# A change to a kernel

A Trainium2 kernel in Tile. Each change is traced through the code before it is run; then its result is given, and at the end why.

## The inputs

From the reference program:

~~~python
D_MODEL = 1024
BATCH = 1
SEQ = 1024
DEPTH = 1
N_MEM = 256
A_HEADS = 4
A_HEAD_DIM = 64
A_V_DIM = 2 * A_HEAD_DIM
B_GROUPS = ((128, 1), (512, 4), (2048, 16))
B_HEADS_PER_GROUP = 4
B_HEAD_DIM = 128
C_HEADS = 4
C_HEAD_DIM = 128
N_BRANCHES = 3
BRANCH_WIDTH = 512
D_FF = -(-8 * D_MODEL // (3 * 256)) * 256
Q_BLOCK = 128
EPS = 1e-6
ALIBI_MAX_BIAS = 8.0
A_QK_COLS = A_HEADS * 2 * A_HEAD_DIM
A_V_COLS = A_HEADS * A_V_DIM
B_COLS = len(B_GROUPS) * B_HEADS_PER_GROUP * B_HEAD_DIM
C_Q_COLS = C_HEADS * C_HEAD_DIM
IN_SIZES = (A_QK_COLS, A_QK_COLS, A_V_COLS, B_COLS, B_COLS, B_COLS, C_Q_COLS)
D_IN = sum(IN_SIZES)
kernel_name = 'gated_hybrid_diff_dilated_memory_block'
_drawn_inputs = setup_inputs
def setup_inputs(seed: int = 0) -> dict:
    key = jax.random.key(seed)
    ks = jax.random.split(key, 32)
    L = DEPTH
    def nrm(k, shape, fan_in):
        return jax.random.normal(k, shape, jnp.float32) * fan_in ** -0.5
    def gain(k, shape):
        return 1.0 + 0.02 * jax.random.normal(k, shape, jnp.float32)
    def small(k, shape, scale):
        return scale * jax.random.normal(k, shape, jnp.float32)
    return {
        'x': jax.random.normal(ks[0], (BATCH, SEQ, D_MODEL), jnp.float32),
        'mem': jax.random.normal(ks[1], (BATCH, N_MEM, D_MODEL), jnp.float32),
        'norm_mix': gain(ks[2], (L, D_MODEL)),
        'w_in': nrm(ks[3], (L, D_MODEL, D_IN), D_MODEL),
        'w_gate': nrm(ks[4], (L, D_MODEL, N_BRANCHES * D_MODEL), D_MODEL),
        'b_gate': small(ks[5], (L, N_BRANCHES * D_MODEL), 0.02),
        'a_q_norm': gain(ks[6], (L, A_HEAD_DIM)),
        'a_k_norm': gain(ks[7], (L, A_HEAD_DIM)),
        'a_lambda_q1': small(ks[8], (L, A_HEAD_DIM), 0.1),
        'a_lambda_k1': small(ks[9], (L, A_HEAD_DIM), 0.1),
        'a_lambda_q2': small(ks[10], (L, A_HEAD_DIM), 0.1),
        'a_lambda_k2': small(ks[11], (L, A_HEAD_DIM), 0.1),
        'a_subln': gain(ks[12], (L, A_V_DIM)),
        'b_q_norm': gain(ks[13], (L, B_HEAD_DIM)),
        'b_k_norm': gain(ks[14], (L, B_HEAD_DIM)),
        'mem_norm': gain(ks[15], (L, D_MODEL)),
        'w_mem_kv': nrm(ks[16], (L, D_MODEL, 2 * C_HEADS * C_HEAD_DIM), D_MODEL),
        'c_q_norm': gain(ks[17], (L, C_HEAD_DIM)),
        'c_k_norm': gain(ks[18], (L, C_HEAD_DIM)),
        'w_branch': nrm(ks[19], (L, N_BRANCHES, BRANCH_WIDTH, D_MODEL), BRANCH_WIDTH),
        'w_out': nrm(ks[20], (L, D_MODEL, D_MODEL), D_MODEL),
        'norm_ffn': gain(ks[21], (L, D_MODEL)),
        'w_ffn_gate': nrm(ks[22], (L, D_MODEL, D_FF), D_MODEL),
        'w_ffn_up': nrm(ks[23], (L, D_MODEL, D_FF), D_MODEL),
        'w_ffn_down': nrm(ks[24], (L, D_FF, D_MODEL), D_FF),
    }
def setup_inputs(seed=0):
    import zlib
    import numpy as np
    out = dict(_drawn_inputs(seed))
    spreads = {}
    factors = {'norm_mix': 3.427,
     'b_gate': 8.0,
     'a_q_norm': 6.006,
     'a_k_norm': 6.427,
     'a_lambda_k1': 8.0,
     'a_lambda_q2': 8.0,
     'a_subln': 6.875,
     'b_q_norm': 8.0,
     'b_k_norm': 8.0,
     'mem_norm': 8.0,
     'c_q_norm': 8.0,
     'c_k_norm': 8.0,
     'norm_ffn': 3.985}
    for name, (base, spread) in spreads.items():
        noise = np.random.default_rng([zlib.crc32(name.encode()), seed]).standard_normal(out[name].shape)
        drawn = base * np.exp(spread * noise) if base else spread * noise
        out[name] = __import__('jax').numpy.asarray(drawn.astype(out[name].dtype))
    for name, factor in factors.items():
        out[name] = (out[name] * factor).astype(out[name].dtype)
    return out
~~~

## The kernel

This version passes the check below. Parts that the changes do not touch are left out, as marked.

~~~python
import math
from functools import partial
from contextlib import ExitStack
import concourse.bass as bass
import concourse.tile as tile
from concourse import mybir
from concourse.masks import make_identity
from concourse._compat import with_exitstack
F32 = mybir.dt.float32
F32R = mybir.dt.float32r
F16 = mybir.dt.float16
I32 = mybir.dt.int32
AF = mybir.ActivationFunctionType
ALU = mybir.AluOpType
AX = mybir.AxisListType
PSUM = bass.MemoryType.PSUM
DRAM = bass.MemoryType.DRAM
P = 128
D = 1024
T = 1024
KT = D // P
NMEM = 256
AH = 4
BH = 4
DFF = 2816
NF = DFF // P
EPS = 1e-6
LAMBDA_INIT = 0.8 - 0.6
BIG = 1e30
A4 = 20
EV_BUFS = {"g": 5, "s": 4, "c": 2, "ws": 2}
EARLY = 3
NG = 12
C_FIRST, C_STEP, A_FIRST, A_STEP, B_FIRST, B_STEP = 2, 0.375, 18, 1.0, 52, 1.64
C_LAG, A_LAG, B_LAG, END_LAG = 1, 0, 8, 2
A_AHEAD = (0, 1, 1, 1, 1, 1, 0, 0)
JOBS_AHEAD = 2
X_ADD = "10011000 00000000"
X_LOW = "00110001 11101110"
KV_LOW = "1110 0000 0111 1011"
T_LOW = "1101 0101 0101 0101"
GATE_ADD = "11011"
T_ORDER = (("T1", (0, 1, 2, 3)), ("T3", (0, 1, 2)), ("T4", (0, 1, 2, 3)), ("T3", (3,)))
SLOPE_A = [2.0 ** (-8.0 * (i + 1) / AH) for i in range(AH)]
SLOPE_B = [2.0 ** (-8.0 * (i + 1) / 12) for i in range(12)]
UNITS = ([(h, 4 + h) for h in range(4)] + [(8, 9), (10, 11)] + [(12 + n, 24 + n) for n in range(12)]
         + [(36 + h, 40 + h) for h in range(4)] + [(44, 45), (46, 47)])
U_AQK, U_AV, U_BQK, U_BV = 0, 4, 6, 18
PK_NMIX, PK_NMEM, PK_NFFN, PK_BG = 0, 8, 16, 24
PK_AQ, PK_AK, PK_SUB, PK_BQ, PK_BK, PK_CQ, PK_CK = range(48, 55)
PK_LAM = 56
PK_COLS = PK_LAM + 4 * 64
@with_exitstack
def hybrid_block_kernel(ctx: ExitStack, tc: tile.TileContext, xT, memT, w_ab, w_cq, w_kv,
                        w_gate, w_br, w_out, w_fg, w_fu, w_fd, pk_d, strip_d, bias0_d, bias1_d, bias2_d, out):
    nc = tc.nc
    def pool(name, bufs=1, space=None, stack=ctx):
        kw = {} if space is None else {"space": space}
        if space is not DRAM:
            kw["reuse_waits"] = "tile"
        return stack.enter_context(tc.tile_pool(name=name, bufs=bufs, **kw))
    def rsqrt(tp, val, n, shape, names, bufs=None):
        z, t = (tp.tile(shape, F32, name=m, bufs=bufs) for m in names)
        nc.scalar.activation(t, val, AF.Ln, bias=cst[:, {64: 0, 128: 1, D: 3, 0: 4}[n]:][:, :1])
        nc.scalar.activation(z, t, AF.Exp, bias=cst[:, 2:3], scale=-0.5)
        nc.vector.tensor_mul(t, z, z)
        nc.vector.scalar_tensor_tensor(out=t, in0=val, scalar=n * EPS, in1=t, op0=ALU.add, op1=ALU.mult)
        nc.vector.scalar_tensor_tensor(out=z, in0=t, scalar=1.5, in1=z, op0=ALU.subtract, op1=ALU.mult, reverse0=True)
        return z
    nc.scalar.preload_act_table_set("natural_log_exp_and_others")
    dram = pool("dram", space=DRAM)
    V, G = nc.vector, nc.gpsimd
    spill = [dram.tile([P, 4, T], F32, name=f"spill{b}") for b in range(3)]
    const = pool("const")
    ident = const.tile([P, P], F32, name="ident")
    make_identity(nc, ident)
    pk = const.tile([P, PK_COLS], F32, name="pk")
    nc.sync.dma_start(out=pk, in_=pk_d)
    cst = const.tile([P, 5], F32, name="cst")
    for i, v in enumerate((64 * EPS, 128 * EPS, -0.5 * math.log(2.0), D * EPS, 0.0)):
        nc.vector.memset(cst[:, i:i + 1], v)
    ones = const.tile([P, P], F32, name="ones")
    nc.vector.memset(ones, 1.0)
    gk = const.tile([P, 8], F32, name="gk")
# ... lines 85 to 91 left out
    gx, gf = (const.tile([P, KT], F32, name=f"g{m}") for m in "xf")
    for g, col in ((gx, PK_NMIX), (gf, PK_NFFN)):
        nc.vector.tensor_scalar(out=g, in0=pk[:, col:col + KT], scalar1=(2.0 * D) ** 0.5, scalar2=None, op0=ALU.mult)
    lams = const.tile([P, 4], F32, name="lams")
    nlam = lams[:, 3:4]
    wp = pool("wp")
    mmp = pool("mmp", 2, PSUM)
    in_turn = tc.keep_in_program_order
    def load_pieces(src, nk, cols, engs=((nc.scalar.copy, nc.gpsimd),), then=None):
        kp = 512 // cols
        pieces = []
        for k0 in range(0, nk, 2 * kp):
            kn = min(2 * kp, nk - k0)
            raw = wp.tile([P, 1024], F32, name="raw", bufs=3)[:, :kn * cols]
            dma = nc.sync.dma_start(out=raw.rearrange("p (a b) -> p a b", b=cols), in_=src[:, k0:k0 + kn])
            if then:
                in_turn(dma)
                then.pop()()
            for k1 in range(0, kn, kp):
                w = min(kp, kn - k1) * cols
                r = raw[:, k1 * cols:k1 * cols + w]
                wh = wp.tile([P, 512], F32R, name="wh", bufs=8)[:, :w]
                wl = wp.tile([P, 512], F32R, name="wl", bufs=8)[:, :w]
                hi, lo = engs[len(pieces) % len(engs)]
                hi(wh, r)
                lo.tensor_sub(wl, r, wh.bitcast(F32))
                pieces.append((wh, wl))
        def at(k):
            i = (k % kp) * cols
            return [t[:, i:i + cols] for t in pieces[k // kp]]
        return at
    big = pool("big", 16)
    hT = [[big.tile([P, 2, 512], F32R, name="t4") for _ in range(KT)] for _ in range(2)]
    att = ctx.enter_context(ExitStack())
    banks = ExitStack()
    def bank_pools():
        return pool("spp", 3, PSUM, banks), pool("tpp", 2, PSUM, banks), pool("opp", 1, PSUM, banks)
    spp, tpp, opp = bank_pools()
    small = pool("small", 3, stack=att)
    def ps_tile(pl, name):
        return pl.tile([P, 512], F32, name=name)
    def project(lhs, pair, w):
        ps = ps_tile(mmp, "mm").rearrange("p (a b) -> p a b", a=2)
        for i in range(2):
            cols = slice((2 * pair + i) * P, (2 * pair + i + 1) * P)
            for kt in range(KT):
                wh, wl = w(kt)
                aH, aL = (lhs[kt][:, s, cols] for s in range(2))
                nc.tensor.matmul(ps[:, i], lhsT=aH, rhs=wh, start=kt == 0, stop=False)
                nc.tensor.matmul(ps[:, i], lhsT=aH, rhs=wl, start=False, stop=False)
                nc.tensor.matmul(ps[:, i], lhsT=aL, rhs=wh, start=False, stop=kt == KT - 1)
        return ps
    strict = [False]
    def pe(ins):
        return in_turn(ins) if strict[0] else ins
    def matmul(out_, l, r, start=True, stop=True):
        return pe(nc.tensor.matmul(out_, lhsT=l, rhs=r, start=start, stop=stop))
    def transpose(out_, in_):
        return pe(nc.tensor.transpose(out=out_, in_=in_, identity=ident))
    def accumulate(ps, w, r, start, stop):
        (wh, wl), (rh, rl) = w, r
        matmul(ps, wh, rh, start, False)
        matmul(ps, wh, rl, False, False)
        matmul(ps, wl, rh, False, stop)
    def product(ps, w, nk, rhs):
        for k in range(nk):
            accumulate(ps, w(k), rhs(k), k == 0, k == nk - 1)
        return ps
    low = [G]
    def half_products(bank, src, rs, nk):
        n = nk * P
        ps = bank()
        wh = wp.tile([P, 512], F32R, name="wh", bufs=8)[:, :n]
        wl = wp.tile([P, 512], F32R, name="wl", bufs=8)[:, :n]
        nc.scalar.copy(wh, src)
        low[0].tensor_sub(wl, src, wh.bitcast(F32))
        return product(ps, lambda k: [t[:, k * P:(k + 1) * P] for t in (wh, wl)], nk, lambda k: [rs[k][:, i] for i in range(2)])
    def halves(srcs, i, nk):
        raw = wp.tile([P, 1024], F32, name="raw", bufs=3)[:, :2 * nk * P].rearrange("p (a b) -> p a b", a=2)
        srcs(i, raw)
        return raw[:, 0], raw[:, 1]
    def first_block(bank, srcs, rs, nk, u2, c11):
        a11, a12 = halves(srcs, 0, nk)
        nc.scalar.copy(u2, half_products(bank, a11, rs["11"], nk))
        nc.vector.tensor_add(c11, half_products(bank, a12, rs["21"], nk), u2)
    def quad(bank, srcs, rs, nk, outs, sums, u2=None):
        (a11, a12), (a21, a22) = (halves(srcs, i, nk) for i in range(2))
        def prod(src, op):
            return half_products(bank, src, rs[op], nk)
# ... lines 181 to 188 left out
        nc.vector.tensor_sub(s2, a22, a11)
        nc.vector.tensor_add(u2, prod(s2, "T2"), u2)
        nc.vector.tensor_sub(a12, a12, s2)
        nc.vector.tensor_add(u3, prod(a11, "T3"), u2)
        nc.vector.tensor_add(a21, a21, a22)
        nc.vector.tensor_sub(c21, u3, prod(a22, "T4"))
        yield 1, 0, c21
        pc = prod(a21, "T1")
        nc.vector.tensor_add(u3, pc, u3)
        yield 1, 1, u3
# ... lines 199 to 201 left out
    def split(dst, src, eng):
        nc.scalar.copy(dst[:, 0], src)
        eng.tensor_sub(dst[:, 1], src, dst[:, 0].bitcast(F32))
    def pieces(w):
        return lambda i, dst: nc.sync.dma_start(out=dst.rearrange("p a (k m) -> p (a k) m", m=P), in_=w[i])
    def norm_rows(nat, n, width, eng=nc.gpsimd):
        nat = nat[:, :n]
        seg = 256 // width
        ss = small.tile([P, 16], F32, name="ss")[:, :n * seg]
        for i in range(0, n, 2):
            sq = natp.tile([P, 2, 256], F32, name="sq", bufs=1)
            nc.scalar.activation(sq, nat[:, i:i + 2], AF.Square)
            nc.vector.reduce_sum(ss[:, i * seg:(i + 2) * seg], sq.rearrange("p a (s b) -> p (a s) b", b=width), axis=AX.X)
        rs = rsqrt(small, ss, width, [P, n * seg], [f"n{n * seg}{m}" for m in "zw"])
        v = nat.rearrange("p a (s b) -> p (a s) b", b=width)
        eng.tensor_mul(v, v, rs[:, :, None].broadcast_to([P, n * seg, width]))
    def rows(n):
        return natp.tile([P, 4, 256], F32, name="nat")[:, :n]
    def store(d, c, nat):
        nc.sync.dma_start(out=d[c], in_=nat)
    def load_rows(pl, d, c):
        nat = pl.tile([P, 4, 256], F32, name="nat", bufs=2)
        nc.sync.dma_start(out=nat, in_=d[c])
        return nat
    def transposes(blocks):
        tp = ps_tile(tpp, "tp")
        for i, b in enumerate(blocks):
            transpose(tp[:, i * P:(i + 1) * P], b)
        return tp
    proj = [dram.tile([2, P, 4, 256], F32, name=f"proj{u}") for u in range(len(UNITS))]
    proj_c = [dram.tile([2, P, 4, 256], F32, name=f"projc{u}") for u in range(2)]
    hopd = {(x, k): dram.tile([P, 2, 512], F32, name=f"hop{x}{k}") for x in ("T1", "T3", "T4") for k in range(4)}
    ckd, cvd = (dram.tile([P, 1024], F32, name=f"c{x}d") for x in "kv")
    vd = [dram.tile([16, 64, P], F32, name=f"vd{h}") for h in range(BH)]
    kst = att.enter_context(ExitStack())
    natp = pool("natp", 5, stack=kst)
    kvp = pool("kvp", stack=kst)
    ckT = kvp.tile([P, 4, NMEM], F32, name="ckT")
    cV = kvp.tile([P, 2, 512], F32, name="cV")
# ... lines 241 to 247 left out
    with ExitStack() as pst:
        tq = pool("tq", 12, stack=pst)
        mT = []
        for k in range(KT // 2):
            t = tq.tile([P, 2, 512], F32R, name="t4")
            mT += [t[:, :, :NMEM], t[:, :, NMEM:]]
        st = pst.enter_context(ExitStack())
        xp = pool("xp", stack=st)
        XE, XL, KVE = ([[(V, G)[int(c)] for c in w] for w in p.split()] for p in (X_ADD, X_LOW, KV_LOW))
        def gained(dst, src, col):
            g = pk[:, col:col + 1]
            nc.scalar.activation(dst[:, 0], src, AF.Copy, scale=g)
            nc.vector.scalar_tensor_tensor(out=dst[:, 1], in0=src, scalar=g, in1=dst[:, 0].bitcast(F32),
                                           op0=ALU.mult, op1=ALU.subtract)
        def load_x(c):
            xs = [xp.tile([P, 2, 512], F32, name="xn", bufs=4) if i < 2 else tq.tile([P, 2, 512], F32, name="t4")
                  for i in range(4)]
            for i, t in enumerate(xs):
                in_turn(nc.sync.dma_start(out=t, in_=xT[i * 2 * P:(i + 1) * 2 * P, c * 512:(c + 1) * 512].rearrange("(a p) t -> p a t", p=P)))
            return [xs[k // 2][:, k % 2] for k in range(KT)]
        def scaled(c, xs):
            acc = xp.tile([P, 512], F32, name="xa")
            for k, x in enumerate(xs):
                sq = xp.tile([P, 512], F32, name="xs", bufs=3) if k else acc
# ... lines 272 to 281 left out
        def load_mem(i):
            in_turn(nc.sync.dma_start(out=ms[i], in_=memT[i * 4 * P:(i + 1) * 4 * P].rearrange("(a p) t -> p a t", p=P)))
            for k in range(4 * i, 4 * i + 4):
                gained(mT[k], ms[i][:, k % 4], PK_NMEM + k)
        load_mem(0)
        w0 = load_pieces(w_kv[0], KT, 256, [(nc.vector.tensor_copy, e) for e in KVE[0]], [partial(load_mem, 1), lambda: None])
        def mem_kv(u):
            ps = project(mT, 0, load_pieces(w_kv[u], KT, 256, [(nc.vector.tensor_copy, e) for e in KVE[u]]) if u else w0)
            dst = rows(2) if u < 2 else cV[:, :, (u - 2) * 256:(u - 1) * 256]
            for i in range(2):
                nc.scalar.activation(dst[:, i], ps[:, i], AF.Copy, scale=rm[:, i:i + 1])
            return dst
# ... lines 294 to 306 left out
        hs = [load_x(0)]
        ck.append(mem_kv(1))
        scaled(0, hs[0])
        hs.append(load_x(1))
        scaled(1, hs[1])
        hops = {"11": hT[0][:4], "21": hT[0][4:], "22": hT[1][4:], "T1": [], "T2": [], "T3": [], "T4": []}
        def hop(name, pl, ks=range(4)):
            for k in ks:
                x = diffs[name][k]
                t = pl.tile([P, 2, 512], F32R, name="t4")
                split(t, x, (V, G)[int(T_LOW.split()[int(name[1]) - 1][k])])
                hops[name].append(t)
        for u in range(2):
            norm_rows(ck[u], 2, 128, nc.vector)
# ... lines 321 to 326 left out
        for c in range(2):
# ... lines 328 to 333 left out
            if c == 0:
                diffs = {f"T{i}": [] for i in range(1, 5)}
                for k in range(4):
# ... lines 337 to 342 left out
                    V.tensor_sub(b22, t2s[:, k % 2], b21)
                    for x, t in (("T1", b11), ("T3", b12), ("T2", t2s[:, k % 2]), ("T4", b22)):
                        diffs[x].append(t)
                for x, ks in T_ORDER:
                    hop(x, tq, ks)
        hop("T2", big)
        st.close()
        lp = pool("lp", stack=pst)
        turn = [0]
        def bank1():
            turn[0] += 1
            pl, name = ((mmp, "mm"), (spp, "sp"), (spp, "sp"), (mmp, "mm"), (spp, "sp"), (opp, "op"))[turn[0] % 6]
            return ps_tile(pl, name)
        def project2(u):
            raws = []
            for i in range(4):
                pl, name = ((wp, "raw"), (lp, "rawp"))[i % 2]
                r = pl.tile([P, 1024], F32, name=name, bufs=3)
                nc.sync.dma_start(out=r.rearrange("p (a b) -> p a b", b=256),
                                  in_=w_ab[u + i // 2][:, 4 * (i % 2):4 * (i % 2) + 4])
                raws.append(r)
            a11, a12, a21, a22 = raws
            def put(src):
                ps = []
                for k in range(2):
                    wh = wp.tile([P, 512], F32R, name="wh", bufs=8)
                    wl = wp.tile([P, 512], F32R, name="wl", bufs=8)
                    r = src[:, k * 512:(k + 1) * 512]
                    nc.scalar.copy(wh, r)
                    nc.gpsimd.tensor_sub(wl, r, wh.bitcast(F32))
                    ps.append((wh, wl))
                return lambda k: [t[:, (k % 2) * 256:(k % 2 + 1) * 256] for t in ps[k // 2]]
            def prod(w, op):
                for j in range(2):
                    ps = bank1().rearrange("p (a b) -> p a b", a=2)
                    for i in range(2):
                        cols = slice((2 * j + i) * P, (2 * j + i + 1) * P)
                        for k in range(4):
                            wh, wl = w(k)
                            aH, aL = (hops[op][k][:, s, cols] for s in range(2))
                            nc.tensor.matmul(ps[:, i], lhsT=aH, rhs=wh, start=k == 0, stop=False)
                            nc.tensor.matmul(ps[:, i], lhsT=aH, rhs=wl, start=False, stop=False)
                            nc.tensor.matmul(ps[:, i], lhsT=aL, rhs=wh, start=False, stop=k == 3)
                    yield slice(2 * j, 2 * j + 2), ps
            s1, s2 = (lp.tile([P, 1024], F32, name="ws", bufs=3) for _ in range(2))
            us = [wp.tile([P, 2, 256], F32, name="eg", bufs=3) if i % 4 else lp.tile([P, 2, 256], F32, name="pu")
# ... lines 389 to 400 left out
            nc.vector.tensor_sub(s2, a12, s2)
            for j, ps in prod(w, "T2"):
                nc.vector.tensor_add(us[j.start // 2], ps, us[j.start // 2])
            c21 = rows(4)
            for j, ps in prod(put(a11), "T3"):
                nc.vector.tensor_add(c21[:, j], ps, us[j.start // 2])
            c12, c22 = rows(4), rows(4)
# ... lines 408 to 434 left out
    strip = ap.tile([P, 27 * 64], F16, name="strip")
    def load_queries_keys(h):
        return [load_rows(ap, proj[U_AQK + h], c) for c in range(2)]
    gates = [dram.tile([P, T], F32, name=f"gate{n}") for n in range(3 * KT)]
    gatep = [[dram.tile([P, 512], F32, name=f"gatep{q}{i}") for i in range(2)] for q in range(NG)]
    def left(src):
        wh = wp.tile([P, 512], F32R, name="wh", bufs=8)
        wl = wp.tile([P, 512], F32R, name="wl", bufs=8)
        nc.scalar.copy(wh, src)
        nc.gpsimd.tensor_sub(wl, src, wh.bitcast(F32))
        return lambda k: [t[:, k * P:(k + 1) * P] for t in (wh, wl)]
    def block(w, rhs):
        ps = bank_f()
        for k in range(4):
            if k:
                yield
            accumulate(ps, w(k), rhs(k), k == 0, k == 3)
        return ps
    def hop_block(w, op):
        return block(w, lambda k: [hops[op][k][:, i] for i in range(2)])
    def gate_ab(q):
        a, u = {}, []
        def prep_11():
            (a[11], a[12]), (a[21], a[22]) = (halves(pieces((w_gate[q], w_gate[q + NG])), i, 4) for i in range(2))
            gate_engs[0].tensor_add(a[21], a[21], a[22])
            gate_engs[1].tensor_sub(a[22], a[21], a[11])
            return left(a[11])
        def run_11(w):
            u.append(early_sum())
            nc.scalar.copy(u[0], (yield from hop_block(w, "11")))
        def run_21(w):
            c11 = early_sum()
            nc.vector.tensor_add(c11, (yield from hop_block(w, "21")), u[0])
            nc.sync.dma_start(out=gates[q][:, :512], in_=c11)
        def prep_t2():
            gate_engs[2].tensor_sub(a[12], a[12], a[22])
            return left(a[22])
        def run_t2(w):
            nc.vector.tensor_add(u[0], (yield from hop_block(w, "T2")), u[0])
            nc.sync.dma_start(out=gatep[q][0], in_=u[0])
        def run_22(w):
            c12 = early_sum()
            nc.vector.tensor_add(c12, (yield from hop_block(w, "22")), u[0])
            nc.sync.dma_start(out=gatep[q][1], in_=c12)
        return ((prep_11, run_11), (lambda: left(a[12]), run_21), (prep_t2, run_t2), (lambda: left(a[12]), run_22))
    def gate_cd(q):
        a, c = {}, {}
        def prep_t3():
            raw = wp.tile([P, 1024], F32, name="raw", bufs=3)
            a[11], c["u"] = raw[:, :512], raw[:, 512:]
            nc.sync.dma_start(out=a[11].rearrange("p (k m) -> p k m", m=P), in_=w_gate[q][:, :4])
            nc.sync.dma_start(out=c["u"], in_=gatep[q][0])
            a[21], a[22] = halves(pieces((w_gate[q], w_gate[q + NG])), 1, 4)
            gate_engs[3].tensor_sub(a[11], a[11], a[21])
            return left(a[11])
        def run_t3(w):
            c[12], c[22] = early_sum(), early_sum()
            nc.sync.dma_start(out=c[12], in_=gatep[q][1])
            nc.vector.tensor_add(c["u"], (yield from hop_block(w, "T3")), c["u"])
        def prep_t1():
            gate_engs[4].tensor_add(a[21], a[21], a[22])
            return left(a[21])
        def run_t1(w):
            ps = yield from hop_block(w, "T1")
            nc.vector.tensor_add(c[22], ps, c["u"])
            nc.vector.tensor_add(c[12], ps, c[12])
            nc.sync.dma_start(out=gates[q + NG][:, 512:], in_=c[22])
            nc.sync.dma_start(out=gates[q][:, 512:], in_=c[12])
        def run_t4(w):
            nc.vector.tensor_sub(c["u"], c["u"], (yield from hop_block(w, "T4")))
            nc.sync.dma_start(out=gates[q + NG][:, :512], in_=c["u"])
# ... lines 506 to 508 left out
    def early_sum():
        return wp.tile([P, 512], F32, name="eg", bufs=3)
    def reload(x):
        hops[x] = [big.tile([P, 2, 512], F32R, name="t4") for _ in range(4)]
        for k in range(4):
            nc.sync.dma_start(out=hops[x][k].bitcast(F32), in_=hopd[x, k])
    def jobs():
        for q in range(NG - 2):
            yield from gate_ab(q)
        two = [gate_ab(q) for q in range(NG - 2, NG)]
        yield from two[0][:2]
        yield from two[1][:2]
        yield lambda: [reload(x) for x in ("T3", "T1")], None
        yield from two[0][2:]
        yield from two[1][2:]
        yield lambda: reload("T4"), None
        for q in range(NG):
            yield from gate_cd(q)
    def blocks_in_turn(todo):
        ready = []
        def more(n):
            while len(ready) < n:
                job = next(todo, None)
                if job is None:
                    return
                got = job[0]()
                if job[1]:
                    ready.append((got, job[1]))
# ... lines 537 to 546 left out
    def some_blocks(share):
        while fill and done[0] < share:
            if next(fill[0], fill) is fill:
                fill.pop(0)
            else:
                done[0] += 1
    def some_gates(share, step=None, lag=0):
        if step is not None:
            steps.append(step)
        with ExitStack() as s_:
            if len(steps) > lag:
                s_.enter_context(tc.issue_after(steps[-1 - lag].ins))
            some_blocks(4 * share)
    with ExitStack() as st:
        cp = pool("cp", stack=st)
        ckT = cp.tile([P, 4, NMEM], F32, name="ckT")
        nc.sync.dma_start(out=ckT.rearrange("p a b -> p (a b)"), in_=ckd)
        cV = cp.tile([P, 2, 512], F32, name="cV")
# ... lines 565 to 568 left out
        for u in range(2):
            qT = [cp.tile([P, T], F32, name="cqT", bufs=4) for _ in range(2)]
# ... lines 571 to 575 left out
            for hh in range(2):
                h = 2 * u + hh
                for c in range(2):
                    pT = cp.tile([P, 2, 512], F32, name="cpT", bufs=2)
                    for i in range(4):
# ... lines 581 to 583 left out
                        nm = small.tile([P, 2], F32, name="cnm")
                        nc.vector.tensor_reduce(out=nm[:, 0:1], in_=sp, op=ALU.min, axis=AX.X)
                        pr = cp.tile([P, NMEM], F32, name="cpr", bufs=3)
                        nc.scalar.activation(pr, sp, AF.Exp, bias=nm[:, 0:1], scale=-1.0, accum_out=nm[:, 1:2])
                        rl = small.tile([P, 1], F32, name="crl")
# ... lines 589 to 595 left out
                    oc = cp.tile([P, 512], F32, name="oc", bufs=2)
# ... lines 597 to 600 left out
    with ExitStack() as st:
        aq = pool("aq", stack=st)
        spa = pool("spa", 2, PSUM, st)
        tpp = pool("tpa", 1, PSUM, st)
        opp = pool("opa", 1, PSUM, st)
        def load_values(h):
            v = ap.tile([P, 4, 256], F32, name="nat", bufs=2).rearrange("p a b -> p (a b)").rearrange("p (k e) -> p k e", k=KT)
            for r2 in range(2):
                for s0 in range(2):
                    vs = proj[U_AV + h // 2].rearrange("c p (a b) e -> p c a b e", a=2)[64 * s0:64 * s0 + 64, :, r2, :,
                                                                                      (h % 2) * P:(h % 2 + 1) * P]
                    vd_ = v[64 * r2:64 * r2 + 64].rearrange("p (b t c) e -> p c t b e", b=2, t=2)[:, :, s0]
                    for r1 in range(2):
                        nc.sync.dma_start(out=vd_[:, r1], in_=vs[:, r1])
            return v
        def split_values(v):
            vH = ap.tile([P, KT, P], F32R, name="vH")
            vL = ap.tile([P, KT, P], F32R, name="vL")
            nc.scalar.copy(vH, v)
            nc.gpsimd.tensor_sub(vL, v, vH.bitcast(F32))
            return vH, vL
        own = (slice(0, 64), slice(64, P))
        def queries_keys(h, nats):
            QS = [aq.tile([P, T], F32R, name="qs", bufs=4) for c in range(2)]
            KA = [aq.tile([P, T], F32R, name="ka", bufs=4) for c in range(2)]
            KB = [aq.tile([P, T], F32R, name="kb", bufs=4) for c in range(2)]
# ... lines 627 to 649 left out
        def scores(qk, h, n, m, lc):
            QS, KA, KB = qk
            off = (11 - (8 * (n % 2) + n // 2)) * 64
            sp = spa.tile([P, T], F32, name="sp")
# ... lines 654 to 657 left out
            tt = aq.tile([P, T], F32, name="s4", bufs=4)
            nm = small.tile([P, 1], F32, name="anm")
# ... lines 660 to 663 left out
        def difference(pr, lc):
            rl = small.tile([P, 1], F32, name="arl")
            nc.vector.reciprocal(rl, lc[:, 1:2])
            nc.vector.scalar_tensor_tensor(out=rl, in0=lc[:, 0:1], scalar=nlam, in1=rl, op0=ALU.mult, op1=ALU.mult)
            nc.vector.scalar_tensor_tensor(out=pr[0], in0=pr[1], scalar=rl, in1=pr[0], op0=ALU.mult, op1=ALU.add)
        def turned(pr, pts, e):
            tp = spa.tile([P, T], F32, name="sp")
            for k in range(KT):
                transpose(tp[:, k * P:(k + 1) * P], pr[0][:, k * P:(k + 1) * P])
            tv = tp.rearrange("p (a b) -> p a b", a=KT)
            hi, lo = (t[:, :, e * P:(e + 1) * P] for t in pts)
            nc.scalar.copy(hi, tv)
            nc.vector.tensor_sub(lo, tv, hi.bitcast(F32))
        def outputs(h, pair, pts, lcs, v):
# ... lines 678 to 687 left out
            u_ = ap.tile([P, 256], F32, name="au")
            sq = ap.tile([P, 256], F32, name="asq")
# ... lines 690 to 695 left out
            vs_ = small.tile([P, 2], F32, name="avs")
# ... lines 697 to 706 left out
        def blocks(n):
            some_blocks(done[0] + n)
# ... lines 709 to 717 left out
        def score(i, m):
            if i < len(todo):
                h, n = todo[i]
                if i % 2 == 0 and m == 0:
                    sums_of[i // 2] = small.tile([P, 2, 2], F32, name="alc", bufs=4)
                tt, last = scores(qks[h], h, n, m, sums_of[i // 2][:, i % 2])
                exps[i, m] = tt
                if m:
                    steps.append(last)
        score(0, 0)
        score(0, 1)
        some_blocks(4 * A_FIRST)
        for i, (h, n) in enumerate(todo):
            if n == 0 and h < AH - 1:
                ahead = queries_keys(h + 1, load_queries_keys(h + 1))
            if i % 2 == 0:
                pts = [aq.tile([P, KT, 256], F32R, name=f"pt{x}") for x in "HL"]
            pr = [exps.pop((i, m)) for m in range(2)]
            difference(pr, sums_of[i // 2][:, i % 2])
            score(i + 1, 0)
            blocks(2 if n % 2 else 1)
            if n % 2 == 0:
                next(behind, None)
            score(i + 1, 1)
            if n % 2 == 0:
                next(behind, None)
            else:
                blocks(1)
            turned(pr, pts, n % 2)
# ... lines 747 to 763 left out
    with ExitStack() as st:
        up = pool("up", stack=st)
        bp = pool("bp", stack=st)
        bias0 = bp.tile([P, 256], F32, name="bias0")
        bias1 = bp.tile([P, 512], F32, name="bias1")
        bias2 = bp.tile([P, 128], F32, name="bias2")
        for t, s in ((bias0, bias0_d), (bias1, bias1_d), (bias2, bias2_d)):
            nc.sync.dma_start(out=t, in_=s)
        biases = (bias0, bias1, bias2)
        mix, oT = [], {}
        def fetch_out(b):
            for k in range(4):
                for c in range(2):
                    oT[b, k, c] = big.tile([P, 2, 512], F32R, name="t4")
                    t = bp.tile([P, 512], F32, name="oa", bufs=2)
                    nc.sync.dma_start(out=t, in_=spill[b][:, k, c * 512:(c + 1) * 512])
                    split(oT[b, k, c], t, nc.gpsimd)
        def branch_a():
            yield lambda: fetch_out(0), None
            def run(d, c):
                def products_(w):
                    if c == 0:
                        mix.append(big.tile([P, 2, 512], F32, name="t4"))
                    nc.scalar.copy(mix[d][:, c], (yield from block(w, lambda k: [oT[0, k, c][:, i] for i in range(2)])))
                return products_
            for d in range(KT):
                ws = []
                def prep(d=d, ws=ws):
                    ws.append(load_pieces(w_br[d], 4, P))
                    return ws[0]
                yield prep, run(d, 0)
                yield lambda ws=ws: ws[0], run(d, 1)
            yield lambda: fetch_out(2), None
        fill.append(blocks_in_turn(branch_a()))
        some_gates(B_FIRST, lag=0)
        def operands(h, g):
            slope = SLOPE_B[4 * g + h]
            bw = (256, 512, 128)[g]
            bias = bp.tile([P, 512], F32, name="bias", bufs=2)[:, :bw]
            nc.gpsimd.tensor_scalar(out=bias, in0=biases[g], scalar1=slope, scalar2=None, op0=ALU.mult)
            qT = bp.tile([P, T], F32, name="bqT", bufs=2)
            kT = bp.tile([P, T], F32, name="bkT", bufs=2)
            for c in range(2):
# ... lines 807 to 809 left out
                if g == 0:
                    nc.scalar.copy(qT.rearrange("p (n r j) -> p r n j", n=8, r=16)[:, 8 * c:8 * c + 8],
                                   tp.rearrange("p (r n j) -> p r n j", r=8, n=8))
                else:
                    nc.scalar.copy(qT[:, cs], tp)
                tp = transposes([nat[:, i, P:2 * P] for i in range(4)])
                nc.scalar.activation(kT[:, cs], tp, AF.Copy, scale=gk[:, 1:2])
            if g == 0:
                vt = bp.tile([P, 9, P], F32, name="vc", bufs=2)
# ... lines 819 to 822 left out
            else:
                vt = bp.tile([P, KT, P], F32, name="bvt", bufs=2)
                vu, vi = (U_BV + h, 1) if g == 1 else (U_BV + 4 + h // 2, h % 2)
                for c in range(2):
                    nc.sync.dma_start(out=vt[:, 4 * c:4 * c + 4], in_=proj[vu][c][:, :, vi * P:(vi + 1) * P])
# ... lines 828 to 830 left out
        for h in range(BH):
            st_mc = bp.tile([P, 3, 2, 8], F32, name="mc", bufs=2)
            U = []
            for g in range(3):
# ... lines 835 to 837 left out
                u_ = up.tile([P, T], F32, name=f"u{g}", bufs=2)
                U.append(u_)
                nms, ls = st_mc[:, g, 0], st_mc[:, g, 1]
                if g == 0:
                    kv_ = kT.rearrange("p (r j) -> p r j", r=16)
                    b0 = bias.rearrange("p (r j) -> p r j", r=16)
                    for q4 in range(2):
                        op = ps_tile(opp, "op")
                        for i in range(4):
# ... lines 847 to 852 left out
                            tt = bp.tile([P, 256], F32, name="bt", bufs=3)[:, :16 * w]
# ... lines 854 to 856 left out
                            pr = bp.tile([P, 256], F32, name="bpr", bufs=3)
                            t3 = tt.rearrange("p (r j) -> p r j", r=16)
                            tp = ps_tile(tpp, "tp")
                            pT = bp.tile([P, 4, P], F32, name="bpT", bufs=3)
# ... lines 861 to 865 left out
                            else:
                                l2 = small.tile([P, 2], F32, name="bl2")
                                parts = [(0, 64), (64, 128)] if n == 0 else [(0, 128), (128, 64)]
                                j0 = 0
                                for k, (o, z) in enumerate(parts):
# ... lines 871 to 878 left out
                            if w == 16:
                                nc.scalar.copy(pT[:, 0:2], tp[:, :256].rearrange("p (a b) -> p a b", a=2))
                            else:
                                for k, (o, z) in enumerate(parts):
                                    nc.scalar.copy(pT[:z, k], tp[:z, k * P:(k + 1) * P])
# ... lines 884 to 890 left out
                elif g == 1:
                    for q4 in range(2):
                        op = ps_tile(opp, "op")
                        for r2 in range(2):
                            r = 2 * q4 + r2
                            tp = ps_tile(tpp, "tp")
                            pT = bp.tile([P, 4, P], F32, name="bpT", bufs=3)
                            for hi in range(2):
# ... lines 899 to 902 left out
                                tt = bp.tile([P, 256], F32, name="bt", bufs=3)
# ... lines 904 to 906 left out
                                pr = bp.tile([P, 256], F32, name="bpr", bufs=3)
# ... lines 908 to 917 left out
                else:
                    for q4 in range(2):
                        op = ps_tile(opp, "op")
                        tp = ps_tile(tpp, "tp")
                        pT = bp.tile([P, 4, P], F32, name="bpT", bufs=3)
# ... lines 923 to 928 left out
                        for i in range(4):
                            n = 4 * q4 + i
                            ii = slice(i * P, (i + 1) * P)
                            tt = bp.tile([P, 256], F32, name="bt", bufs=3)[:, :P]
# ... lines 933 to 935 left out
                            pr = bp.tile([P, 256], F32, name="bpr", bufs=3)[:, :P]
# ... lines 937 to 946 left out
            mr = bp.tile([48, P], F32, name="mr", bufs=1)
            nc.vector.tensor_copy(mr, tp)
            md = dram.tile([3, 2, T], F32, name="md", bufs=2)
# ... lines 950 to 953 left out
            mm_ = bp.tile([P, 3, 2, 8], F32, name="mm_", bufs=1)
            nc.sync.dma_start(out=mm_, in_=md.rearrange("g q (p i) -> p g q i", i=8))
            mn = bp.tile([P, 2, 8], F32, name="mn", bufs=1)
            nc.vector.tensor_tensor(out=mn[:, 0], in0=mm_[:, 0, 0], in1=mm_[:, 1, 0], op=ALU.min)
            nc.vector.tensor_tensor(out=mn[:, 0], in0=mn[:, 0], in1=mm_[:, 2, 0], op=ALU.min)
            eg = bp.tile([P, 3, 8], F32, name="eg", bufs=1)
            el = bp.tile([P, 3, 8], F32, name="el", bufs=1)
# ... lines 961 to 967 left out
            wd = dram.tile([3, T], F32, name="wd", bufs=2)
            nc.sync.dma_start(out=wd.rearrange("g (p i) -> p g i", i=8), in_=eg)
            W = up.tile([P, 3, T], F32, name="W", bufs=1)
# ... lines 971 to 978 left out
    att.close()
    pb = pool("pb", 6, PSUM)
    ev = pool("ev")
    a4 = pool("a4", A4)
    turn = [0]
    def bank():
        turn[0] += 1
        return ps_tile(mmp, "mm") if turn[0] % 4 == 0 else ps_tile(pb, "pb")
    def t4(pl, dt=F32R):
        return pl.tile([P, 2, 512], dt, name="t4")
    def t2(name):
        return ev.tile([P, 512], F32, name=name, bufs=EV_BUFS[name])
    CS = [slice(c * 512, (c + 1) * 512) for c in range(2)]
    def right(pl, src, eng):
        t = t4(pl)
        split(t, src, eng)
        return t
    def rights(blocks, pls, gain, scale):
        rs, t2s = {}, []
        n = len(blocks)
        def make(name, srcs):
            rs[name] = [right(pls[name][i], x, V) for i, x in enumerate(srcs)]
        for i, ((b11, b12), (b21, b22)) in enumerate(blocks):
            for b, g in ((b12, i), (b22, i + n)):
                V.scalar_tensor_tensor(out=b, in0=b, scalar=gain[:, g:g + 1], in1=scale, op0=ALU.mult, op1=ALU.mult)
            V.tensor_sub(b11, b12, b11)
            t2s.append(t2("s"))
            V.tensor_sub(t2s[-1], b22, b11)
            rs.setdefault("T2", []).append(right(pls["T2"][i], t2s[-1], V))
        for (b11, b12), (b21, b22) in blocks:
            V.tensor_sub(b12, b22, b12)
        make("T3", [b[0][1] for b in blocks])
        for i, ((b11, b12), (b21, b22)) in enumerate(blocks):
            V.tensor_sub(b21, t2s[i], b21)
        make("T4", [b[1][0] for b in blocks])
        make("T1", [b[0][0] for b in blocks])
        make("22", [b[1][1] for b in blocks])
        return rs
    def outs(*tags):
        return [partial(t2, tag) for tag in tags]
    sums, = outs("ws")
    G_OUTS, S_OUTS = outs(*"gggg"), outs(*"ssss")
    def blocks_of(ts_):
        return [[[t[:, c] for c in range(2)] for t in p_] for p_ in ts_]
    def gate_of(n, c):
        g = t2("g")
        nc.sync.dma_start(out=g, in_=gates[n][:, CS[c]])
        nc.scalar.activation(g, g, AF.Sigmoid, bias=pk[:, PK_BG + n:PK_BG + n + 1])
        return g
    x1 = mix
    x1d = dram.tile([KT, P, T], F32, name="x1d")
    def branch(b, d, c, wb):
        return product(bank(), wb, 4, lambda k: (oT[b, k, c][:, 0], oT[b, k, c][:, 1]))
    def gated(b, d, c, wb):
        g = gate_of(b * KT + d, c)
        V.tensor_mul(g, branch(b, d, c, wb), g)
        V.tensor_add(mix[d][:, c], mix[d][:, c], g)
    def whole_gate(n):
        g = t4(a4, F32)
        nc.sync.dma_start(out=g.rearrange("p a b -> p (a b)"), in_=gates[n])
        nc.scalar.activation(g, g, AF.Sigmoid, bias=pk[:, PK_BG + n:PK_BG + n + 1])
        return g
    def gated_first(d, wb):
        g0, g2 = whole_gate(d), whole_gate(2 * KT + d)
        V.tensor_mul(mix[d], mix[d], g0)
        for c in range(2):
            V.tensor_mul(g2[:, c], branch(2, d, c, wb), g2[:, c])
        V.tensor_add(mix[d], mix[d], g2)
    mh, wo, pss = {}, {}, {}
    def split_mix(d, c, pl):
        mh[d, c] = right(pl, mix[d][:, c], V)
    def load_out(d):
        raw = wp.tile([P, 1024], F32, name="raw", bufs=3)
        nc.sync.dma_start(out=raw.rearrange("p (k m) -> p k m", m=P), in_=w_out[d])
        wo[d] = [right(a4, raw[:, i * 512:(i + 1) * 512], G) for i in range(2)]
    def out_block(d, c):
        xt = t2("c")
        nc.sync.dma_start(out=xt, in_=xT[d * P:(d + 1) * P, CS[c]])
        ps = bank()
        for k in range(KT):
            accumulate(ps, [wo[d][k // 4][:, i, k % 4 * P:(k % 4 + 1) * P] for i in range(2)],
                       [mh[k, c][:, i] for i in range(2)], k == 0, k == KT - 1)
        x = x1[d][:, c]
        V.tensor_add(x, ps, xt)
        nc.sync.dma_start(out=x1d[d][:, CS[c]], in_=x)
        sq = t2("s")
        nc.scalar.activation(sq, x, AF.Square)
        if c not in pss:
            pss[c] = [ps_tile(mmp, "mm"), 0]
        pss[c][1] += 1
        nc.tensor.matmul(pss[c][0], lhsT=ones, rhs=sq, start=pss[c][1] == 1, stop=pss[c][1] == KT)
    def row_scale(c):
        return rsqrt(ev, pss[c][0], D, [P, 512], ("g", "g"), EV_BUFS["g"])
    h2 = {"11": [], "21": []}
    def norm_first(k, r, rst):
        i = k + 4 * (r == "21")
        V.scalar_tensor_tensor(out=x1[i][:, 0], in0=x1[i][:, 0], scalar=gf[:, i:i + 1], in1=rst, op0=ALU.mult, op1=ALU.mult)
        h2[r].append(right(big if k % 2 else a4, x1[i][:, 0], V))
    for d in range(KT):
        gated_first(d, load_pieces(w_br[2 * KT + d], 4, P))
    for c in range(2):
        for k in range(4):
            o = t2("c")
            nc.sync.dma_start(out=o, in_=spill[1][:, k, CS[c]])
            oT[1, k, c] = right(a4, o, G)
    for d in range(KT):
        gated(1, d, 0, load_pieces(w_br[KT + d], 4, P))
        split_mix(d, 0, big)
    for d in range(KT):
        load_out(d)
        out_block(d, 0)
        gated(1, d, 1, load_pieces(w_br[KT + d], 4, P))
    tc.keep_in_program_order(nc.scalar.preload_act_table_set("natural_log_exp_and_others"))
    for d in range(KT):
        split_mix(d, 1, a4 if d < 4 else big)
    rst = row_scale(0)
    for n, d in enumerate(reversed(range(KT))):
        out_block(d, 1)
        norm_first(n % 4, ("11", "21")[n // 4], rst)
    HF = NF // 2
    OPS = ("11", "21", "T2", "T3", "T4", "T1", "22")
    actd = {op: dram.tile([P, HF, 512], F32, name=f"act{op}") for op in OPS}
    gs, early = {}, {}
    def gate(f, i, c, blk):
        nc.scalar.activation(blk, blk, AF.Silu)
        gs[f, i, c] = blk
    def act(f, i, c, blk):
# ... lines 1106 to 1111 left out
        if i == c:
            nc.sync.dma_start(out=actd["22" if i else "11"][:, f], in_=t)
        elif i:
            nc.sync.dma_start(out=actd["21"][:, f], in_=t)
        else:
            right_sums(f)
    def right_sums(f):
        if f < EARLY:
            gs[f, 0, 0] = t2("c")
            nc.sync.dma_start(out=gs[f, 0, 0], in_=actd["11"][:, f])
        (b11, b12), (b21, b22) = [[gs.pop((f, i, c)) for c in range(2)] for i in range(2)]
        t1, t4_, t2_ = [ups.pop((f, i, c)) for i, c in ((0, 1), (1, 0), (1, 1))]
        V.tensor_sub(t1, b12, b11)
        V.tensor_sub(b12, b22, b12)
        V.tensor_sub(t2_, b22, t1)
        V.tensor_sub(t4_, t2_, b21)
        for op, t in (("T1", t1), ("T3", b12), ("T2", t2_), ("T4", t4_)):
            nc.sync.dma_start(out=actd[op][:, f], in_=t)
    ups = {}
    stages = ((w_fg, G_OUTS, gate), (w_fu, S_OUTS, act))
    def ahead(f):
        for w, to, then in stages:
            u2, c11 = t2("g") if 2 * f + (w is w_fu) < 3 else early_sum(), t2("c")
            first_block(partial(ps_tile, pb, "pb"), pieces((w[f],)), h2, 4, u2, c11)
            early[f, then] = u2
            then(f, 0, 0, c11)
    rst = row_scale(1)
    for f in range(EARLY):
        low[0] = V if f else G
        ahead(f)
    bl = blocks_of([(x1[k], x1[k + 4]) for k in range(4)])
    h2 |= rights(bl, {**{x: [a4] * 4 for x in ("T2", "T1", "T3", "T4")}, "22": [big] * 4}, gf, rst)
    wd, groups = {}, [range(k, min(k + 2, HF)) for k in range(0, HF, 2)]
    def load_down(i, j, pls):
        for g, pl in zip(groups, pls):
            t = t4(pl, F32)[:, :len(g)]
            nc.sync.dma_start(out=t, in_=w_fd[i][:, j * HF + g[0]:j * HF + g[0] + len(g)])
            for k in g:
                wd[i, j, k] = t[:, k - g[0]]
    for f in range(HF):
        for w, to, then in stages:
            low[0] = V if f == 0 and w is w_fg else G
            for b in quad(bank, pieces((w[f], w[f + HF])), h2, 4, to, sums, early.get((f, then))):
                then(f, *b)
        if f == 0:
            load_down(0, 0, [big] * 6)
    def down(op, left):
        ps = [bank() for _ in range(4)]
        for g in groups:
            raw = wp.tile([P, 1024], F32, name="raw", bufs=3).rearrange("p (a b) -> p a b", a=2)[:, :len(g)]
            nc.sync.dma_start(out=raw, in_=actd[op][:, g[0]:g[0] + len(g)])
            for k in g:
                r = right(a4, raw[:, k - g[0]], V)
                src = left(k)
                wh = wp.tile([P, 512], F32R, name="wh", bufs=8)
                wl = wp.tile([P, 512], F32R, name="wl", bufs=8)
# ... lines 1168 to 1172 left out
    def store_out(i, d, c, t, eng=None):
        d += 4 * i
        if eng is not None:
            x = early_sum()
            nc.sync.dma_start(out=x, in_=x1d[d][:, CS[c]])
            eng.tensor_add(t, t, x)
        nc.sync.dma_start(out=out[d * P:(d + 1) * P, CS[c]], in_=t)
    def s2_of(k):
        a11, a12, a21, a22 = (wd[i, j, k] for i in range(2) for j in range(2))
        V.tensor_sub(a11, a11, a21)
        s2 = sums()
        V.tensor_sub(s2, a22, a11)
        V.tensor_sub(a12, a12, s2)
        return s2
    def s1_of(k):
        V.tensor_add(wd[1, 0, k], wd[1, 0, k], wd[1, 1, k])
        return wd[1, 0, k]
    load_down(0, 1, [big] * 6)
    u2s, u3s = [t2("g") for _ in range(4)], [t2("s") for _ in range(4)]
    for d, ps in enumerate(down("11", lambda k: wd[0, 0, k])):
        nc.scalar.copy(u2s[d], ps)
    load_down(1, 0, [big] * 4 + [a4] * 2)
    for d, ps in enumerate(down("21", lambda k: wd[0, 1, k])):
        t = t2("c")
        V.tensor_add(t, ps, u2s[d])
        store_out(0, d, 0, t, G)
    load_down(1, 1, [a4] * 6)
    for d, ps in enumerate(down("T2", s2_of)):
        V.tensor_add(u2s[d], ps, u2s[d])
    for d, ps in enumerate(down("T3", lambda k: wd[0, 0, k])):
        V.tensor_add(u3s[d], ps, u2s[d])
    for d, ps in enumerate(down("T4", lambda k: wd[1, 1, k])):
        t = t2("c")
        V.tensor_sub(t, u3s[d], ps)
        store_out(1, d, 0, t, G)
    for d, ps in enumerate(down("T1", s1_of)):
        V.tensor_add(u3s[d], ps, u3s[d])
        store_out(1, d, 1, u3s[d], G)
# ... lines 1211 to 1217 left out
_INS = ["xT", "memT", "w_ab", "w_cq", "w_kv", "w_gate", "w_br", "w_out", "w_fg", "w_fu", "w_fd",
        "pk", "strip", "bias0", "bias1", "bias2"]
def _layout(inputs):
# ... lines 1221 to 1223 left out
    def tok(v):
        return v.reshape(64, 4, 4, -1).transpose(2, 1, 0, 3).reshape(T, -1)
    a["xT"] = tok(i["x"][0]).T
    a["memT"] = i["mem"][0].T
    def kblocks(w, cols):
        k, n = w.shape
        return w.reshape(k // P, P, n // cols, cols).transpose(2, 1, 0, 3)
    w = kblocks(i["w_in"][0], P)
    def pairs(ps):
        return np.stack([np.concatenate([w[c] for c in u], axis=-1) for u in ps])
# ... lines 1234 to 1242 left out
    def cols(v):
        return v.reshape(-1, P).T
    lam = np.concatenate([i[n][0] for n in ("a_lambda_q1", "a_lambda_k1", "a_lambda_q2", "a_lambda_k2")])
    a["pk"] = np.concatenate([
        cols(i["norm_mix"][0]), cols(i["mem_norm"][0]), cols(i["norm_ffn"][0]), cols(i["b_gate"][0]),
        np.tile(i["a_q_norm"][0], 2)[:, None], np.tile(i["a_k_norm"][0], 2)[:, None], cols(i["a_subln"][0]),
# ... lines 1249 to 1254 left out
    def masked(dist, ok):
        return np.where(ok, dist, BIG).astype(np.float32)
# ... lines 1257 to 1267 left out
def kernel(**inputs):
# ... lines 1269 to 1272 left out
    args = [nc.dram_tensor(f"in_{n}", v.shape, mybir.dt.from_np(v.dtype), kind="ExternalInput").ap()
            for n, v in arrays.items()]
    args.append(nc.dram_tensor("out_0", (D, T), F32, kind="ExternalOutput").ap())
# ... lines 1276 to 1281 left out
~~~

## The check

Each version is built for the chip and then run in the instruction-level simulator with its race detector on. The run must end, and the outputs must be finite and agree with the reference within bounds. A version can fail by a data race, a semaphore race, a deadlock, NaN or inf, wrong values, a read of memory that it has not written, or a refusal by the build. The simulator fills memory that was never written with NaN and refuses most reads of bytes that still belong to an earlier tile. Tile gives a tile its slot at its first write; tiles of one tag take their slots in the order in which the code first writes them, while other ready work may be reordered; a deadlock over slots is found when the kernel is built. The race detector takes semaphore waits and drains, with what follows from them, as order. Queue order serves between TensorE's matmuls and transposes, except in the row-tile case below; on another engine it does not order a compute instruction's write after an earlier compute instruction's read, whatever the distance. It also counts as data races, when nothing orders them, two engines on one PSUM bank and 32-partition quadrant, reads included; two matmuls from different row tiles of one tiling mode into one bank and quadrant; and two Pool instructions in which different Q7 cores both read or both write the same 16 partitions, the cores being counted from each operand's start partition. A wait on an engine's compute instruction covers its earlier compute instructions. Most reads of SBUF or PSUM bytes last written under another tensor's name are refused, padding included.

## Change 1, to the kernel above

~~~diff
--- before.py
+++ after.py
@@ -27,7 +27,7 @@
 EPS = 1e-6
 LAMBDA_INIT = 0.8 - 0.6
 BIG = 1e30
-A4 = 20
+A4 = 16
 EV_BUFS = {"g": 5, "s": 4, "c": 2, "ws": 2}
 EARLY = 3
 NG = 12
@@ -979,6 +979,7 @@
     att.close()
     pb = pool("pb", 6, PSUM)
     ev = pool("ev")
+    a4x = pool("a4x", 4)
     a4 = pool("a4", A4)
     turn = [0]
     def bank():
@@ -1080,7 +1081,7 @@
         for k in range(4):
             o = t2("c")
             nc.sync.dma_start(out=o, in_=spill[1][:, k, CS[c]])
-            oT[1, k, c] = right(a4, o, G)
+            oT[1, k, c] = right(a4 if c else a4x, o, G)
     for d in range(KT):
         gated(1, d, 0, load_pieces(w_br[KT + d], 4, P))
         split_mix(d, 0, big)
@@ -1090,7 +1091,7 @@
         gated(1, d, 1, load_pieces(w_br[KT + d], 4, P))
     tc.keep_in_program_order(nc.scalar.preload_act_table_set("natural_log_exp_and_others"))
     for d in range(KT):
-        split_mix(d, 1, a4 if d < 4 else big)
+        split_mix(d, 1, a4x if d < 4 else big)
     rst = row_scale(0)
     for n, d in enumerate(reversed(range(KT))):
         out_block(d, 1)
@@ -1140,7 +1141,7 @@
         low[0] = V if f else G
         ahead(f)
     bl = blocks_of([(x1[k], x1[k + 4]) for k in range(4)])
-    h2 |= rights(bl, {**{x: [a4] * 4 for x in ("T2", "T1", "T3", "T4")}, "22": [big] * 4}, gf, rst)
+    h2 |= rights(bl, {**{x: [a4] * 4 for x in ("T2", "T3", "T4")}, "T1": [a4x] * 4, "22": [big] * 4}, gf, rst)
     wd, groups = {}, [range(k, min(k + 2, HF)) for k in range(0, HF, 2)]
     def load_down(i, j, pls):
         for g, pl in zip(groups, pls):
~~~

### Trace

1. Hunks in order.
   - `A4 = 16`: pool `a4`, tag `t4`, falls from 20 slots to 16.
   - `a4x = pool("a4x", 4)`: a new SBUF pool, four slots, also used through `t4(pl)` with shape [P, 2, 512].
   - `oT[1, k, c]`: the c = 0 tiles go to `a4x`, the c = 1 tiles stay in `a4`.
   - `split_mix(d, 1, ...)`: for d < 4, `mh[d, 1]` moves from `a4` to `a4x`.
   - `rights`: the four "T1" tiles move from `a4` to `a4x`; T2, T3 and T4 stay in `a4`.

2. Space and legality. Each tile is 2*512*4 = 4096 bytes per partition, and 16 + 4 slots equal the former 20, so the total does not grow. The moved tiles keep dtype, shape and writer: `split` writes `dst[:, 0]` on ScalarE and `dst[:, 1]` on `eng`, so every byte is written before `product` or `accumulate` reads it. This closes.

3. `a4x` over time. Its first tenants are `oT[1, 0..3, 0]`, last read by `gated(1, 7, 0)`. The next are `mh[0..3, 1]`, written after that loop and last read in `out_block(0, 1)`. The third are the T1 tiles, written in `make("T1", ...)` after all `out_block` calls. Never more than four are live, and each group waits only on earlier work. This pool closes.

4. `a4` at its first uses. `gated_first` makes two `whole_gate` tiles for each of eight d. Their last reads are the `V.tensor_mul` and `V.tensor_add` of the same call, so they free as they go. Then `oT[1, 0..3, 1]` take four slots. Their readers are `gated(1, d, 1)` for d = 0..7, so all four stay held until the matmuls of `gated(1, 7, 1)`.

5. `load_out(d)` makes two `a4` tiles, `wo[d]`, for each d. When can one be freed? `out_block(d, 1)` still reads `wo[d]`, and it also reads `mh[k, 1]` for all eight k. Those come from `split_mix(k, 1, ...)`, which reads `mix[k][:, 1]` after `gated(1, k, 1)`. No `wo` tile can therefore be freed before all eight `gated(1, k, 1)` have run.
   - d = 0: 4 + 2 = 6 slots held.
   - d = 3: 4 + 8 = 12.
   - d = 5: 4 + 12 = 16, full.
   - d = 6: `wo[6][0]` needs a seventeenth slot.
   The earlier code fits: sixteen `wo` tiles plus four c = 1 tiles make 20, the c = 0 tiles having been released after `gated(1, 7, 0)`.

6. Could `gated(1, 6, 1)` and `gated(1, 7, 1)` be scheduled ahead of the blocked `wo[6]` write, freeing the `oT` slots? Their `raw` tiles need not block: there are three slots, two held by `load_out(6)` and `load_out(7)`, and the third can be passed on once `load_pieces` has consumed it. The PSUM tag decides.
   - `bank()` has counted 16 turns in `gated_first` and 8 in the c = 0 loop.
   - In the d loop, `out_block(d, 0)` takes turn 25 + 2d and `gated(1, d, 1)` takes 26 + 2d.
   - For d = 6 these are 37 and 38. Neither is a multiple of 4, so both tiles have tag `pb`.

7. Tiles of one tag are first written in code order. The `pb` tile of turn 37 is first written by the k = 0 matmul of `out_block(6, 0)`, whose stationary operand is `wo[6][0]`. That matmul waits on the blocked slot. The `pb` tile of turn 38, in `gated(1, 6, 1)`, has to be first written after it, so that product cannot begin, even with free banks among the six.

8. The cycle: `wo[6][0]` waits for an `a4` slot; the four `oT[1, k, 1]` slots wait for `gated(1, 6, 1)`; its bank tile waits for the bank tile of `out_block(6, 0)`; that waits for `wo[6][0]`. The twelve `wo` slots cannot help, by step 5: they need `mh[6, 1]`, which needs the same `gated(1, 6, 1)`.

9. Remaining places. In `norm_first`, the four `a4` tiles would follow the release of `wo[7]` and later pairs. In `rights`, T2, T3 and T4 make 12 tiles beside those four in `a4`, exactly 16. Neither adds a fault.

10. Weighing: the moves into `a4x` are sound, but in the output loop 16 `wo` tiles and four `oT` tiles need 20 places in a pool of 16. The slot cycle does not depend on the schedule, so the forecast is a deadlock found while the kernel is built, before any simulation.

Verdict before the run: it deadlocks (chance of passing: 3 in 100).

### Result

The version deadlocked.

~~~text
DeadlockException: Deadlock detected!
Tile t4_14762 (needed by I-14763, InstTensorCopy from kernel.py::203) is waiting for a slot of tag 't4' (without tag= or offset=, a tile's tag is its name) of pool 'a4' (bufs=16); all of that tag's slots are held by t4_14141, t4_14146, t4_14151, t4_14156, t4_14377, t4_14380, t4_14442, t4_14445, t4_14506, t4_14509, t4_14570, t4_14573, t4_14634, t4_14637, t4_14698, t4_14701.
Tile t4_14901 (needed by I-14902, InstTensorCopy from kernel.py::203) is waiting for a slot of tag 't4' (without tag= or offset=, a tile's tag is its name) of pool 'big' (bufs=16); all of that tag's slots are held by t4_13231, t4_13346, t4_13425, t4_13529, t4_13596, t4_13631, t4_13666, t4_13735, t4_14183, t4_14210, t4_14237, t4_14264, t4_14291, t4_14318, t4_14345, t4_14372.
Tile c_14920 (needed by I-14921, InstDMACopy from kernel.py::1057) is waiting for a slot of tag 'c' (without tag= or offset=, a tile's tag is its name) of pool 'ev' (bufs=2); all of that tag's slots are held by c_14768, c_14832.
Tile raw_15391 (needed by I-15392, InstDMACopy from kernel.py::206) is waiting for a slot of tag 'raw' (without tag= or offset=, a tile's tag is its name) of pool 'wp' (bufs=3); all of that tag's slots are held by raw_14760, raw_14824, raw_15349.
Tile wh_15370 (needed by I-15372, InstTensorCopy from kernel.py::166) is waiting for a slot of tag 'wh' (without tag= or offset=, a tile's tag is its name) of pool 'wp' (bufs=8); all of that tag's slots are held by wh_14802, wh_15228, wh_15246, wh_15269, wh_15287, wh_15311, wh_15329, wh_15352.
If the tiles on a line above must be live at the same time, raise bufs= for their tag or give some of them another tag.
  line 1277, in kernel: with tile.TileContext(nc, schedule_with_timeline_sim=True) as tc:
~~~

## Trying a fix

Steps 5 to 8 found this: `t4_14762` is `wo[6][0]`; the 16 holders in `a4` are the c = 1 `oT` tiles `t4_14141` to `t4_14156` and twelve `wo` tiles. The repair must keep those four outside `a4`; exchanging the two `oT` pools keeps the split.

~~~diff
--- before.py
+++ after.py
@@ -1082,5 +1082,5 @@
             o = t2("c")
             nc.sync.dma_start(out=o, in_=spill[1][:, k, CS[c]])
-            oT[1, k, c] = right(a4 if c else a4x, o, G)
+            oT[1, k, c] = right(a4x if c else a4, o, G)
     for d in range(KT):
         gated(1, d, 0, load_pieces(w_br[KT + d], 4, P))
~~~

The c = 0 tiles leave `a4` after `gated(1, 7, 0)`, before the output loop, so 16 `wo` tiles fit. In `a4x`, `mh[0..3, 1]` follows the last read in `gated(1, 7, 1)`, then T1 follows. Space stays equal. The risk is the down phase: eight `wd` tiles in `a4` leave eight slots for `right`, four fewer than before, but those tiles are short-lived. A pass is likely. Chance of passing: 90 in 100.

The patched version passed the check.

The pass confirms that the patched version builds and meets the check; it was not run on a chip. The patch cures the fault and needs no other line. In return, `mh[0..3, 1]` can be written only once `gated(1, 7, 1)` has read the c = 1 tiles. "The repair must keep those four outside `a4`" is too strong: the sum asks only for 20 places, so going back to one pool of 20 slots, without `a4x`, would also serve. It does not follow that any four of the 20 tiles could go into `a4x`: a `wo` tile there is freed only by `out_block(d, 1)`, which needs all of `mh[0..3, 1]`, and one of these would wait for that tile's slot.

## Why change 1 failed

The deciding rule, that tiles of one tag are first written in code order, comes from the check's own text. It keeps the product of `gated(1, 6, 1)` behind that of `out_block(6, 0)`, so the `oT` slots are not released early. Before the change, one pool of 20 slots protected these lines: the slots of the c = 0 tiles passed to the last `wo` pairs after `gated(1, 7, 0)`. The split left those slots in `a4x`, where no `wo` tile could take them.

On a chip. The build stops while the instructions are being ordered, so no program exists and nothing reaches a chip.

The trace in hindsight. The forecast was right. Step 5 decided it, with the bank order of steps 6 and 7, which keeps `gated(1, 6, 1)` from running early; recounted, turns 37 and 38 are both `pb`. The raw prediction also holds: `raw_14760` and `raw_14824`, likely those of `load_out(6)` and `load_out(7)`, are held while later work has used the third slot. Step 9's counts, 4 + 12 = 16 in `a4`, apply unchanged to the patched version, and its pass agrees with them.

To carry over. When a pool is split and its tiles are shared out anew, count each part separately at its fullest moment, here sixteen `wo` tiles beside four `oT` tiles, and check whether the readers that free a slot can run before the tile that waits for it.
